# A change to a kernel

A Trainium2 kernel in raw Bass. Each change is traced through the code before it is run; then its result is given, and at the end why.

## The inputs

From the reference program:

~~~python
D_MODEL = 1024
BATCH = 1
SEQ = 512
DEPTH = 2
N_MIX_HEADS = 16
HEAD_DIM = D_MODEL // N_MIX_HEADS
N_HEADS_DIL = 6
DILATED_PAIRS = ((128, 1), (512, 4), (2048, 16))
N_HEADS_DIFF = 4
DIFF_QK_DIM = HEAD_DIM // 2
N_HEADS_SB = 6
D_MIX = (N_HEADS_DIL + N_HEADS_DIFF + N_HEADS_SB) * HEAD_DIM
IN_SIZES = (N_HEADS_DIL * HEAD_DIM,) * 3 + (N_HEADS_DIFF * 2 * DIFF_QK_DIM,) * 2 + (N_HEADS_DIFF * HEAD_DIM,) + (N_HEADS_SB * HEAD_DIM,) * 3
D_IN = sum(IN_SIZES)
D_FF = 2816
Q_BLOCK = 128
NORM_EPS = 1e-6
N_NORMS = 6
D_MIX_2 = D_MODEL
HG_WIDTH = D_MIX_2 // 2
HG_HEAD_DIM = 128
HG_HEADS = HG_WIDTH // HG_HEAD_DIM
HG_CHUNK = 64
NSA_WIDTH = D_MIX_2 - HG_WIDTH
NSA_HEAD_DIM = 64
NSA_HEADS = NSA_WIDTH // NSA_HEAD_DIM
NSA_KV_GROUPS = 2
NSA_HPG = NSA_HEADS // NSA_KV_GROUPS
CMP_BLOCK = 32
CMP_STRIDE = 16
CMP_HIDDEN = 128
SLC_BLOCK = 64
SLC_TOPK = 16
SLC_LOCAL = 2
WINDOW = 512
Q_BLOCK_2 = 64
N_BUCKETS = 32
MAX_DISTANCE = 128
ALPHA = (2.0 * DEPTH) ** 0.25
def setup_inputs(seed=0):
    out = dict(first_inputs(seed))
    for name, value in second_inputs(seed + 1).items():
        if name != "x":
            out[name + "_2"] = value
    return out
def setup_inputs(seed=0):
    import zlib
    import numpy as np
    out = dict(_drawn_inputs(seed))
    spreads = {}
    factors = {'diff_subln_gain': 3.321,
     'hg_lb_param_2': 4.544,
     'hg_norm_w_2': 8.0,
     'cmp_pos_k_2': 64.0,
     'cmp_pos_v_2': 47.011,
     'rel_bias_2': 8.0}
    for name, (base, spread) in spreads.items():
        noise = np.random.default_rng([zlib.crc32(name.encode()), seed]).standard_normal(out[name].shape)
        drawn = base * np.exp(spread * noise) if base else spread * noise
        out[name] = __import__('jax').numpy.asarray(drawn.astype(out[name].dtype))
    for name, factor in factors.items():
        out[name] = (out[name] * factor).astype(out[name].dtype)
    return out
~~~

## The kernel

This version passes the check below. Parts that the changes do not touch are left out, as marked.

~~~python
from contextlib import ExitStack
import math
import numpy as np
import concourse.bass as bass
from concourse import mybir
F32 = mybir.dt.float32
F32R = mybir.dt.float32r
BF16 = mybir.dt.bfloat16
ALU = mybir.AluOpType
ACT = mybir.ActivationFunctionType
AX_X = mybir.AxisListType.X
P = 128
S = 512
# ... lines 14 to 34 left out
NSA = 8
# ... lines 36 to 50 left out
def build(nc, t):
    ctx = ExitStack()
    with ctx:
        bank = [ctx.enter_context(nc.psum_tensor(f"bank{i}", [P, 512], F32)) for i in range(8)]
# ... lines 55 to 68 left out
        mats = at("mats", 26112, [P, 7, P])
# ... lines 70 to 135 left out
        o_taken = sem("o_taken")
        z_ready = sem("z_ready")
        z_abs = sem("z_abs")
# ... lines 139 to 151 left out
        early_out = sem("early_out")
# ... lines 153 to 212 left out
        onesD, blk64, negL, ident, negones = (mats[:, i, :] for i in (MEAN, HEAD_MEAN, NEG_FROM, IDENT, NEG1))
        def slot_sem(eng, n, i=0, per=0):
            eng.wait_ge(slot_in[n % NSLOT], i * (16 * per // NSLOT) + 16 * (n // NSLOT + 1))
        def landed(eng, n, i=0, per=0):
# ... lines 217 to 234 left out
        def product(eng, out, n, c0, c1, hi, lo, first, last, per=0):
# ... lines 236 to 239 left out
        def load(eng, n, src, width, i=0, per=0):
# ... lines 241 to 259 left out
        def hi(eng, n, width=WIDE, i=0, per=0):
# ... lines 261 to 270 left out
        def lo(eng, n, width=WIDE, i=0, per=0):
# ... lines 272 to 286 left out
        def add_squares(eng, r, m, i=0, per=0):
# ... lines 288 to 304 left out
        def pe_stat_out(eng, r, before, after, into):
            eng.wait_ge(sq_used, 8 * r + 7 + 2)
            eng.matmul(bank[6][:, :], onesD, acc, start=True, stop=False, skip_group_check=True)
            keep_warm(eng, before, into, S // 2)
            eng.wait_ge(sq_ready, 8 * r + 8)
            eng.matmul(bank[6][:, :], onesD, sq[:, 1, :], start=False, stop=True,
                       skip_group_check=True).then_inc(stat_ready, 1)
            keep_warm(eng, after, into)
        def pe_stat_in(eng, p, columns=False):
            eng.wait_ge(xsq_summed, p + 1)
            if columns:
                for tile in range(NT):
                    eng.matmul(bank[3][:, tile:tile + 1], acc[:, tile * P:(tile + 1) * P],
                               onesD[:, 0:1], start=True, stop=True, skip_group_check=True)
            eng.matmul(bank[6][:, :], onesD, acc, start=True, stop=True).then_inc(stat_ready, 1)
        def act_root(eng, q, eps, on=6):
            if on == 6:
                eng.wait_ge(stat_ready, q + 1)
            else:
                eng.wait_ge(sq_used, 8 * q + 8 + 2)
            eng.activation(lnv, bank[on][:, :], ACT.Ln, bias=eps).then_inc(ln_ready, 1)
            eng.wait_ge(ln_ready, q + 1)
            eng.activation(rs, lnv, ACT.Exp, scale=-0.5).then_inc(rs_ready, 1)
        def act_split(eng, xr, gains, fourth):
            for m in range(KD):
                if m == 4:
                    hi(eng, fourth)
                eng.wait_ge(x_ready, xr + m + 1)
                eng.activation(hH[:, m, :], xT[:, m, :], ACT.Copy, scale=gains[:, m:m + 1]).then_inc(h_hi, 1)
                eng.activation(yT[:, m, :], xT[:, m, :], ACT.Square).then_inc(xsq_ready, 1)
        def rest(eng, h0, m, gains):
            eng.wait_ge(h_hi, h0 + m + 1)
            if gains is None:
                eng.tensor_tensor(hL[:, m, :], xT[:, m, :], hH[:, m, :], ALU.subtract).then_inc(h_ready, 1)
            else:
                eng.scalar_tensor_tensor(hL[:, m, :], xT[:, m, :], gains[:, m:m + 1], hH[:, m, :],
                                         ALU.mult, ALU.subtract).then_inc(h_ready, 1)
        def scaled(eng, n, m, g):
            eng.scalar_tensor_tensor(yT[:, m, :], yT[:, m, :], g[:, m:m + 1], rs,
                                     ALU.mult, ALU.mult).then_inc(t_ready, 1)
        def moved(eng, n, m, b):
            eng.wait_ge(t_ready, n + m + 1)
            if b is None:
                eng.tensor_tensor(xT[:, m, :], xT[:, m, :], yT[:, m, :], ALU.add).then_inc(x_ready, 1)
            else:
                eng.tensor_scalar(xT[:, m, :], yT[:, m, :], b[:, m:m + 1], None, ALU.add).then_inc(x_ready, 1)
        def vector_lo(eng, n):
            eng.wait_ge(w_hi, n + 1)
            eng.wait_ge(w_lo, n)
            h, l = parts_of(n)
            eng.tensor_tensor(l, ring[:, n % NSLOT, :], h, ALU.subtract).then_inc(w_lo, 1)
        def dve_post(eng, q, n, g, third, h0=None, gains=None, b=None):
            vector_lo(eng, third)
            eng.wait_ge(rs_ready, q + 1)
            scaled(eng, n, 0, g)
            for m in range(KD + 1):
                if m < KD:
                    moved(eng, n, m, b)
                if m + 1 < KD:
                    scaled(eng, n, m + 1, g)
                if m >= 1 and h0 is not None:
                    rest(eng, h0, m - 1, gains)
            vector_lo(eng, third + 1)
        THIRD_BANKS = (4, 5)
        JOINT_BANKS = (0, 2, 1)
        def joint_of(eng, n, h0, banks):
            landed(eng, n + len(banks) - 1)
            for kc in range(KD):
                eng.wait_ge(h_hi, h0 + kc + 1)
                for u, b in enumerate(banks):
                    high, low = (v[:, kc * P:(kc + 1) * P] for v in parts_of(n + u))
                    eng.matmul(bank[b][:, :], high, hH[:, kc, :], start=(kc == 0), stop=False, skip_group_check=True)
                    eng.matmul(bank[b][:, :], low, hH[:, kc, :], start=False, stop=False, skip_group_check=True)
                eng.wait_ge(h_ready, h0 + kc + 1)
                for u, b in enumerate(banks):
                    mm = eng.matmul(bank[b][:, :], parts_of(n + u)[0][:, kc * P:(kc + 1) * P], hL[:, kc, :],
                                    start=False, stop=(kc == KD - 1), skip_group_check=True)
                    if kc == KD - 1:
                        mm.then_inc(slots_done, 1)
        def keep_warm(eng, times, into, columns=S):
            for _ in range(times):
                eng.matmul(bank[into][:, 0:columns], ident, mats[:, 0:columns // P, :], start=True, stop=True,
                           skip_group_check=True)
# ... lines 388 to 393 stand in the diff
                eng.wait_ge(sq_used, 8 * r + 9)
                if t:
                    eng.wait_ge(half_root, 1)
                eng.matmul(bank[6][:, at], onesD, acc[:, at], start=True, stop=False, skip_group_check=True)
                return
            if t:
                eng.wait_ge(sq_ready, 8 * r + 8)
            else:
                eng.wait_ge(half_sq, 1)
            eng.matmul(bank[6][:, at], onesD, sq[:, 1, at], start=False, stop=True,
                       skip_group_check=True).then_inc((half_stat, stat_ready)[t], 1)
        def pe_down_halves(eng, n, r, free):
            m = KD - 1
            free(eng, m)
            def part(s, t, between={}):
                at = HALVES[t]
                for b in range(DOWN[s]):
                    kc = sum(DOWN[0:s]) + b
                    if b in between:
                        between[b]()
                    mm = product(eng, bank[HALF_BANKS[t]][:, at], n + s, b * P, (b + 1) * P,
                                 guH[:, kc, at], guL[:, kc, at], kc == 0, kc == KF - 1)
                return mm
            landed(eng, n)
            part(0, 0)
            part(0, 1).then_inc(slots_done, 1)
            landed(eng, n + 1)
            part(1, 0)
            landed(eng, n + 2)
            part(2, 0, {5: lambda: pe_half_stat(eng, r, 0, False)}).then_inc(half_y, 1)
            part(1, 1, {2: lambda: pe_half_stat(eng, r, 0, True)}).then_inc(slots_done, 1)
            part(2, 1, {5: lambda: pe_half_stat(eng, r, 1, False)}).then_inc(slots_done, 1)
        def pe_enter_halves(eng, n, h0, banks, r):
            def piece(u, kc, t):
                at = HALVES[t]
                a, b = (v[:, kc * P:(kc + 1) * P] for v in parts_of(n + u))
                out, x, y = bank[banks[u]][:, at], hH[:, kc, at], hL[:, kc, at]
# ... lines 431 to 436 stand in the diff
                    if u == 0:
                        eng.wait_ge(half_hi, kc + 1)
                        eng.wait_ge(half_lo, kc + 1)
# ... lines 440 to 445 stand in the diff
                for u in range(3):
                    mm = piece(u, kc, 1 if kc < SPLIT else 2)
                    if kc == KD - 1:
                        mm.then_inc(slots_done, 1)
        def pe_ffn(eng, c, n0, h0, free, stat=None, norm=None, halves=None):
            def slot(i, k, u, per=0, banks=None):
                n = n0 + 2 * k + u
                landed(eng, n, i, 4)
                out = bank[k + 2 * u if banks is None else banks[u]]
                for kc in range(KD):
                    mm = product(eng, out[:, :], n, kc * P, (kc + 1) * P,
                                 hH[:, kc, :], hL[:, kc, :], kc == 0, kc == KD - 1, per)
                mm.then_inc(slots_done, 1)
            eng.wait_ge(g_free, KF * c + 2)
            if n0:
                joint_of(eng, n0, h0, JOINT_BANKS)
            slot(0, 1, 1)
            if stat is not None:
                pe_stat_in(eng, stat)
                for u in range(2):
                    slot(1, 0, u, 4, THIRD_BANKS)
                eng.wait_ge(g_scaled, KF * c + 2)
                eng.wait_ge(gsteps, 3 * KF * c + 2)
                for u in range(2):
                    slot(1, 1, u, 4)
            with eng.Fori(1 if stat is None else 2, KF // 2) as i:
                for k in range(2):
                    eng.wait_ge(g_free, i * 2 + (KF * c + k + 1))
                    for u in range(2):
                        slot(i, k, u, 4)
            n1 = n0 + 2 * KF
            def down(m, i=0, per=0, first=False):
                free(eng, m, i, per)
                kc = 0
                within = () if norm is None else pe_within(norm)
                for s, tiles_ in enumerate(DOWN):
                    n = n1 + 3 * m + s
                    landed(eng, n, i, 3 * per)
                    for b in range(tiles_):
                        if within and (m, kc) == (6, 6):
                            within[0](eng)
                        if within and (m, kc) == (7, KF - 2):
                            within[1](eng)
                        if first and kc in (0, KF - 2, KF - 1):
                            eng.wait_ge(g_free, KF * (c + 1) + 2 - (2, 1, 0)[(0, KF - 2, KF - 1).index(kc)])
                        mm = product(eng, bank[4 + m % 2][:, :], n, b * P, (b + 1) * P,
                                     guH[:, kc, :], guL[:, kc, :], kc == 0, kc == KF - 1)
                        kc += 1
                    mm.then_inc(slots_done, 1)
            down(0, first=True)
            down(1)
            with eng.Fori(0, 3 if norm is None and halves is None else 2) as i:
                down(2, i, 2)
                down(3, i, 2)
            if halves is not None:
                down(6)
                pe_down_halves(eng, n1 + 3 * (KD - 1), halves, free)
            if norm is not None:
                down(6)
                down(7)
        def rms_free(q):
            def wait(eng, m, i=0, per=0):
                if 8 * q + m >= 2:
                    eng.wait_ge(sq_ready, i * per + (8 * q + m - 1))
                    eng.wait_ge(y_done, i * per + (8 * q + m + 1))
            return wait
        def ln_free(q):
            def wait(eng, m, i=0, per=0):
                eng.wait_ge(y_done, i * per + (8 * q + m + 1))
            return wait
        def act_y(eng, r, n1, per_tile, m, i=0, per=0):
            eng.wait_ge(slots_done, i * (per * per_tile) + (n1 + per_tile * (m + 1)))
            eng.wait_ge(sq_used, i * per + (8 * r + m + 1))
            eng.activation(sq[:, m % 2, :], bank[4 + m % 2][:, :], ACT.Square).then_inc(sq_ready, 1)
        def dve_y(eng, r, m, i=0, per=0):
            add_squares(eng, r, m, i, per)
            dst = yT[:, m, :] if per == 0 else yT[:, bass.ds(i * per + m, 1), :].rearrange("p a s -> p (a s)")
            eng.tensor_copy(dst, bank[4 + m % 2][:, :]).then_inc(y_done, 1)
        def dve_ys(eng, r, halves=False):
# ... lines 525 to 573 left out
        def act_silu(eng, c, n0, stat=None):
# ... lines 575 to 653 left out
        def act_down(eng, n1, take, within=None, halves=False):
# ... lines 655 to 675 left out
        def act_ffn(eng, c, r, n0, q, halves=False):
# ... lines 677 to 735 left out
        def pe_proj_T(eng, n0, a, z, banks, h0=None, stat=None):
# ... lines 737 to 780 left out
        def pe_proj_N(eng, n0, banks, w=512, per=(2, 2, 2, 2), taken=None, after={}, between={}):
# ... lines 782 to 801 left out
        def dve_proj_N(eng, n0, banks, dst, w=512, slots=4, scale=None, order=range(NT)):
# ... lines 803 to 814 left out
        prob = [sc.take(S) for _ in range(4)]
# ... lines 816 to 842 left out
        def pe_soft(eng):
# ... lines 844 to 859 left out
            def turn(u):
# ... lines 861 to 863 left out
                for g in range(2):
# ... lines 865 to 867 left out
                    for j in range(i + 1):
                        mm = eng.transpose(bank[TURNED[g]][:, j * P:(j + 1) * P],
                                           prob[(first_map[u] + g) % PR][:, j * P:(j + 1) * P], ident)
                    mm.then_inc(p_turn, 1)
            def pv(pair):
                eng.wait_ge(p_back, 2 * NT * (pair + 1))
                if pair:
                    eng.wait_ge(o_taken, pair)
                for j in range(NT):
                    for g in range(2):
                        h = 2 * pair + g
                        mm = eng.matmul(bank[HEADS_OUT][g * DH:(g + 1) * DH, j * P:S],
                                        V1[:, j, h * DH:(h + 1) * DH], probT[:, g, j, j * P:S],
                                        start=(j == 0), stop=(j == NT - 1), skip_group_check=True)
# ... lines 882 to 905 left out
        def dve_soft(eng):
# ... lines 907 to 926 left out
            def take(pair):
                b = bank[HEADS_OUT][:, :]
                if pair < DIL // 2:
                    eng.wait_ge(o_hi, pair + 1)
                    eng.tensor_tensor(OUT_L[pair], b, OUT_H[pair], ALU.subtract).then_inc(o_taken, 1)
                else:
                    n = pair - DIL // 2
                    eng.wait_ge(d_rs, 2 * n + 2)
                    eng.scalar_tensor_tensor(dfull[:, n, :], b, subg, lnv, ALU.mult, ALU.mult).then_inc(o_taken, 1)
# ... lines 936 to 950 left out
                        if k >= PR:
                            eng.wait_ge(p_turn, 2 * (maps[k - PR][0] + 1))
                        eng.tensor_tensor_reduce(prob[k % PR][:, 0:w], bank[k % 4][:, 0:w],
                                                 tab1[:, 2 * pair + g, S - w:S], 1.0, 3.0e38, ALU.add, ALU.min,
                                                 stat[:, k % PR:k % PR + 1]).then_inc(p_max, 1)
                if 1 <= u <= len(units):
                    post(u - 1)
        def act_soft(eng):
            def back(u):
                pair, i = units[u]
                for g in range(2):
                    eng.wait_ge(p_turn, 2 * u + g + 1)
                    if pair and i == 0:
                        eng.wait_ge(o_ready, pair)
                    eng.activation(probT[:, g, 0:i + 1, i * P:(i + 1) * P],
                                   bank[TURNED[g]][:, 0:(i + 1) * P].rearrange("p (j s) -> p j s", j=i + 1),
                                   ACT.Copy).then_inc(p_back, 1)
            def take(pair):
                eng.wait_ge(o_ready, pair + 1)
                b = bank[HEADS_OUT][:, :]
                if pair < DIL // 2:
                    eng.activation(OUT_H[pair], b, ACT.Copy).then_inc(o_hi, 1)
                else:
                    if pair > DIL // 2:
                        eng.wait_ge(d_sum, pair - DIL // 2)
                    eng.activation(dsq, b, ACT.Square).then_inc(d_sq, 1)
            def root(n):
                eng.wait_ge(d_sum, n + 1)
                if n:
                    eng.wait_ge(o_taken, DIL // 2 + n)
                eng.activation(lnv, bank[3 + 3 * n][:, :], ACT.Ln, bias=EPS_RMS).then_inc(d_rs, 1)
                eng.wait_ge(d_rs, 2 * n + 1)
                eng.activation(lnv, lnv, ACT.Exp, scale=-0.5).then_inc(d_rs, 1)
            for u in range(len(units) + LAG + 1):
                if u < len(units):
                    w = (units[u][1] + 1) * P
                    for k in range(first_map[u], len(maps)):
                        if maps[k][0] != u:
                            break
                        eng.wait_ge(p_max, k + 1)
                        eng.activation(prob[k % PR][:, 0:w], prob[k % PR][:, 0:w], ACT.Exp, scale=-1.0,
                                       bias=stat[:, k % PR:k % PR + 1],
                                       accum_out=stat[:, 16 + k % PR:17 + k % PR]).then_inc(p_exp, 1)
                if LAG <= u < len(units) + LAG:
                    back(u - LAG)
                if late_done(u) is not None:
                    hi(eng, late_slot(late_done(u) + 2))
                if u - LAG >= NT and (u - LAG) % NT == 0:
                    take((u - LAG) // NT - 1)
                if u - LAG == NT * (DIL // 2 + 1) + 1:
                    root(0)
            root(1)
        def pool_diff(eng):
            for n in range(2):
                m = DIL // 2 + n
                eng.wait_ge(o_taken, m + 1)
                eng.tensor_copy(OUT_H[m], dfull[:, n, :]).then_inc(d_out, 1)
                eng.wait_ge(d_out, 2 * n + 1)
                eng.tensor_tensor(OUT_L[m], dfull[:, n, :], OUT_H[m], ALU.subtract).then_inc(d_out, 1)
        def zcols(a, c0, c1):
            return (c0 - 384, c1 - 384) if a == 3 else (c0, c1)
        Z_ORDER = (0, 1, 3, 2)
        def zb(h, a):
            return bank[3 * (h % 2) + [0, 1, 2, 1][a]]
        def z_pair(eng, pair, parts=(0, 1, 3, 2)):
            heads = (2 * pair, 2 * pair + 1)
            if pair:
                eng.wait_ge(z_w, 8 * pair)
            for a in parts:
                c0, c1 = zcols(a, a * P, S)
                for h in heads:
                    lo = (h % 2) * DH
                    eng.matmul(zb(h, a)[:, c0:c1], projT[lo:lo + DH, KC + pair, a * P:(a + 1) * P],
                               projT[lo:lo + DH, QC + pair, a * P:S], start=(a != 3), stop=False,
                               skip_group_check=True)
                for h in heads:
                    mm = eng.matmul(zb(h, a)[:, c0:c0 + P], matsb[:, 0, :], matsb[:, 1, :],
                                    start=False, stop=True, skip_group_check=True)
                    if a == 2:
# ... lines 1030 to 1035 stand in the diff
                        c0, c1 = zcols(a, b * P, S)
                        for part in (spH, spL):
                            mm = eng.matmul(zb(h, a)[:, c0:c1], negR[:, 0 if a == b else 1, :],
                                            part[:, h % 2, triangle(b):triangle(b) + (NT - b) * P],
                                            start=False, stop=True, skip_group_check=True)
                mm.then_inc(z_cum, 1)
            def pv(pair):
                eng.wait_ge(z_w, 8 * (pair + 1))
                eng.wait_ge(o_taken, 5 + pair)
                for a in range(NT):
                    for h in (2 * pair, 2 * pair + 1):
                        lo = (h % 2) * DH
                        mm = eng.matmul(bank[7][lo:lo + DH, a * P:S],
                                        V1[:, a, 640 + h * DH:640 + (h + 1) * DH],
                                        wts[:, h % 2, triangle(a):triangle(a) + (NT - a) * P],
                                        start=(a == 0), stop=(a == NT - 1), skip_group_check=True)
                        if a == NT - 1:
                            mm.then_inc(z_pv, 1)
            for pair in range(SB // 2):
                if pair:
                    z_pair(eng, pair)
                    pv(pair - 1)
                pe_early1(eng, 2 * pair)
                cum(2 * pair)
                pe_early1(eng, 2 * pair + 1, (0, 1))
                cum(2 * pair + 1)
                pe_early1(eng, 2 * pair + 1, (2, 3, 4))
            pv(SB // 2 - 1)
            for m in range(SB, KD):
                pe_early1(eng, m)
        def dve_stick(eng):
            def take(pair):
                eng.wait_ge(o_hi, DIL // 2 + pair + 1)
                eng.tensor_tensor(OUT_L[5 + pair], bank[7][:, :], OUT_H[5 + pair],
                                  ALU.subtract).then_inc(o_taken, 1)
            def softplus(h, a):
                c0, c1 = zcols(a, a * P, S)
                sp = softp[:, h % 2, triangle(a):triangle(a) + c1 - c0]
                eng.scalar_tensor_tensor(sp, zb(h, a)[:, c0:c1], 0.0, sp, ALU.max, ALU.add).then_inc(z_sp, 1)
            for h in range(SB):
                eng.wait_ge(z_ready, h + 1)
                eng.wait_ge(z_ln, h + 1)
                if h >= 2:
                    eng.wait_ge(z_cum, h - 1)
                softplus(h, Z_ORDER[0])
                for n, b in enumerate(Z_ORDER):
                    if n + 1 < NT:
                        softplus(h, Z_ORDER[n + 1])
                    sp, high, low = (v[:, h % 2, triangle(b):triangle(b) + (NT - b) * P] for v in (softp, spH, spL))
                    eng.wait_ge(z_sp, 4 * h + n + 1)
                    eng.tensor_copy(high, sp).then_inc(z_parts, 1)
                    eng.wait_ge(z_parts, 8 * h + 2 * n + 1)
                    eng.tensor_tensor(low, sp, high, ALU.subtract).then_inc(z_parts, 1)
                if h >= 2 and h % 2:
                    take(h // 2 - 1)
            take(2)
        def act_stick(eng):
            def first(h):
                eng.wait_ge(z_ready, h + 1)
                if h:
                    eng.wait_ge(z_ln, h)
                for a in range(NT):
                    c0, c1 = zcols(a, a * P, S)
                    t0 = triangle(a)
                    eng.activation(absz[:, t0:t0 + c1 - c0], zb(h, a)[:, c0:c1], ACT.Abs).then_inc(z_abs, 1)
                eng.wait_ge(z_abs, 4 * (h + 1))
                eng.activation(absz, absz, ACT.Exp, scale=-1.0).then_inc(z_exp, 1)
                eng.wait_ge(z_exp, h + 1)
                if h >= 2:
                    eng.wait_ge(z_parts, 8 * (h - 1))
                eng.activation(softp[:, h % 2, :], absz, ACT.Ln, bias=1.0).then_inc(z_ln, 1)
            def weights(h):
                eng.wait_ge(z_cum, h + 1)
                if h >= 2:
                    eng.wait_ge(z_pv, h - 1)
                for a in range(NT):
                    c0, c1 = zcols(a, a * P, S)
                    t0 = triangle(a)
                    eng.activation(wts[:, h % 2, t0:t0 + c1 - c0], zb(h, a)[:, c0:c1], ACT.Exp).then_inc(z_w, 1)
# ... lines 1115 to 1136 left out
        def pe_tile(eng, out, n0, per, m, made, parts_h, parts_l, qs=None):
# ... lines 1138 to 1150 left out
        A1_MADE = [(o_taken, 3), None, None, (d_out, 2), (d_out, 4)]
        B1_MADE = [(o_taken, 6), (o_taken, 7), (o_taken, 8)]
        def pe_early1(eng, m, qs=None):
            if m:
                eng.wait_ge(early_out, m)
# ... lines 1156 to 1158 left out
        def act_early1(eng, m):
            eng.wait_ge(*tile_end(n_out, A1, m, 0))
            eng.activation(early[:, m, :], bank[6][:, :], ACT.Copy).then_inc(early_out, 1)
# ... lines 1162 to 1168 left out
        def act_out1(eng):
            for m in range(KD):
# ... lines 1171 to 1174 left out
                if m in (1, 3, 5, 7):
                    hi(eng, n_out + A1 + 2 + (1, 3, 5, 7).index(m))
        def dve_out1(eng):
# ... lines 1178 to 1184 left out
            eng.wait_ge(early_out, KD)
# ... lines 1186 to 1206 left out
        def start_layer(block):
            names = sorted(nsem, key=lambda name: nsem[name].num)
            cuts = [0] + [names.index([n for n in names if n in found][k]) for k in (3, 6, 9)] + [len(names)]
# ... lines 1210 to 1220 left out
            def _(sp):
                clear(sp, 0)
            @block.scalar
            def _(act):
                clear(act, 1)
            @block.vector
            def _(dve):
                clear(dve, 2)
            @block.gpsimd
            def _(pool):
                clear(pool, 3)
        onehot, rb, rows8 = mix[0:33, 0:640], mix[0:33, 640:648], mix[0:8, 648:1288]
        def bias_table(first, count, step):
            return bass.AP(tensor=t["spread"].tensor, offset=first * 640 + P - 1,
                           ap=[[NSA * 640 - 1, P], [step * 640, count], [1, S]])
# ... lines 1236 to 1238 left out
        def pe_first(eng):
            def high(n, kc, v, first=False):
                return eng.matmul(bank[JOINT_BANKS[n]][:, :], parts_of(n)[0][:, kc * P:(kc + 1) * P], v[:, kc, :],
                                  start=first, stop=False, skip_group_check=True)
            def low(n, kc):
                return eng.matmul(bank[JOINT_BANKS[n]][:, :], parts_of(n)[1][:, kc * P:(kc + 1) * P], hH[:, kc, :],
                                  start=False, stop=(kc == KD - 1), skip_group_check=True)
# ... lines 1246 to 1269 left out
        with nc.Block() as block:
            @block.sync
            def _(sp):
# ... lines 1273 to 1277 left out
                sp.dma_start(mats[:, :, :], t["mats"]).then_inc(par_in, 16)
# ... lines 1279 to 1283 left out
                sp.dma_start(t["spread"], t["row"].unsqueeze(0).broadcast_to([P, NSA, 640])).then_inc(bias_out, 16)
                slot_sem(sp, 4)
            @block.tensor
            def _(pe):
                pe_first(pe)
            @block.scalar
            def _(act):
# ... lines 1291 to 1304 left out
            def _(dve):
# ... lines 1306 to 1314 left out
                dve.tensor_copy(matsb[:, 0, :], ident)
                dve.tensor_copy(matsb[:, 1, :], mats[:, MASK, :])
# ... lines 1317 to 1319 left out
            def _(pool):
# ... lines 1321 to 1343 left out
        for layer in range(DEPTH):
            with nc.Block() as block:
                @block.sync
                def _(sp):
# ... lines 1348 to 1362 left out
                def _(pe):
# ... lines 1364 to 1376 left out
                def _(act):
# ... lines 1378 to 1397 left out
                def _(dve):
# ... lines 1399 to 1437 left out
                def _(pool):
# ... lines 1439 to 1452 left out
        tab2 = mix[:, forget_at:forget_at + NSA * S].rearrange("p (h s) -> p h s", h=NSA)
# ... lines 1454 to 1565 left out
        def pe_compress(eng):
# ... lines 1567 to 1569 left out
            for kind, (w1, src) in enumerate(((w1k, winK), (w1v, winV))):
                for i in range(16):
                    mm = eng.matmul(bank[0][:, kind * 64:kind * 64 + 2 * NCMP], w1[:, i, :], src[:, i, :],
                                    start=(i == 0), stop=(i == 15), skip_group_check=True)
            mm.then_inc(c_hid, 1)
        def pe_compress_out(eng):
            eng.wait_ge(c_act, 1)
            for g in range(2):
                eng.matmul(bank[6][g * DH:(g + 1) * DH, 0:NCMP], w2k, chid[:, 0, g * NCMP:(g + 1) * NCMP],
                           start=True, stop=True, skip_group_check=True)
            for r in range(4):
                g = r % 2
                mm = eng.matmul(bank[7][32 * r:32 * r + NCMP, 0:DH], chid[:, 1, g * NCMP:(g + 1) * NCMP], w2v,
                                start=True, stop=True, skip_group_check=True)
# ... lines 1584 to 1608 left out
        def pe_turn(eng, j, kcs=range(KD)):
# ... lines 1610 to 1619 left out
        def pe_hgrn_turn(eng):
            eng.wait_ge(f_act, 8)
            for h in range(HG):
                for b in range(NT):
                    mm = eng.transpose(bank[K_BANKS[h]][:, b * P:(b + 1) * P], kN[:, b, h * P:(h + 1) * P], ident)
                mm.then_inc(k_turn, 1)
        def pe_hgrn_suffix(eng):
# ... lines 1627 to 1630 left out
            for b in range(3):
                eng.matmul(bank[SUF_BANKS[b]][:, :], mats[:, AFTER, :], LF[:, b, :],
# ... lines 1633 to 1677 left out
        def pe_hgrn(eng):
# ... lines 1679 to 1681 left out
            def scores(u):
# ... lines 1683 to 1687 left out
                for l in range(LEVELS):
# ... lines 1689 to 1695 left out
                    for k, q, w in tiles:
                        eng.matmul(out[k:k + QUART, at + q:at + q + w], KL[:, u % 2, l, k:k + QUART],
                                   QR[:, u % 2, l, q:q + w], start=True, stop=True, skip_group_check=True)
                for k in range(0, P, QUART):
                    mm = eng.matmul(bank[3][k:k + QUART, 3 * P + k:3 * P + k + QUART],
                                    kT[:, h, b * P + k:b * P + k + QUART],
                                    projT[:, HQ + h, b * P + k:b * P + k + QUART], start=True, stop=True,
                                    skip_group_check=True)
# ... lines 1704 to 1721 left out
            def output(u):
# ... lines 1723 to 1729 left out
                mm = eng.matmul(o, HV[:, b, h * P:(h + 1) * P], scs[:, u % 2, :], start=True,
                                stop=(b == 0), skip_group_check=True)
                if b:
                    n = 3 * h + b - 1
                    eng.wait_ge(st_ready, n + 1)
                    mm = eng.matmul(o, ST[:, n % 4, :], QI[:, u % 4, :], start=False, stop=True,
                                    skip_group_check=True)
# ... lines 1737 to 1833 left out
                            eng.wait_ge(u_ready, n + 1)
                            if n >= 4:
                                eng.wait_ge(ho_ready, (n - 4) // 3 * NT + (n - 4) % 3 + 2)
                            if b == 0:
                                eng.tensor_copy(ST[:, n % 4, :], bank[7][:, 0:P]).then_inc(st_ready, 1)
                            else:
                                eng.wait_ge(st_ready, n)
                                eng.scalar_tensor_tensor(ST[:, n % 4, :], ST[:, (n - 1) % 4, :],
                                                         E[:, u % 2, 1023:1024], bank[7][:, 0:P],
                                                         ALU.mult, ALU.add).then_inc(st_ready, 1)
                if u >= 8 and u % NT == 0:
                    dve_head_out(eng, u // NT - 2)
        def pool_hgrn(eng):
            def gated(h, part):
                full = projT[:, HGT + h, :]
                if part == 0:
                    eng.wait_ge(hout, h + 1)
                    eng.wait_ge(silu_g, 4)
                    eng.tensor_tensor(full, tmp[:, h % 2, :], full, ALU.mult).then_inc(hmix, 1)
                elif part == 1:
                    eng.wait_ge(hmix, 3 * h + 1)
                    eng.tensor_copy(guH[:, HQ + h, :], full).then_inc(hmix, 1)
                else:
                    eng.wait_ge(hmix, 3 * h + 2)
                    eng.tensor_tensor(guH[:, HGT + h, :], full, guH[:, HQ + h, :], ALU.subtract).then_inc(hmix, 1)
            eng.wait_ge(k_back, 4)
            for u in range(HU + 1):
                if late2_done(u) is not None:
                    n = n_in2 + T2_SLOT[T2_EARLY + late2_done(u)] + 2
                    lo(eng, n, width(n))
                if u >= 9 and (u - 9) % NT < 3:
                    gated((u - 9) // NT, (u - 9) % NT)
            for u in range(HU + 1, HU + 8):
                if (u - 9) % NT < 3:
                    gated((u - 9) // NT, (u - 9) % NT)
        sc.at = both_at
        pslot = [sc.take(4 * S).rearrange("p (w g s) -> p w g s", w=2, g=2) for _ in range(2)]
        pslot.append(mix[:, span_at:span_at + 4 * S].rearrange("p (w g s) -> p w g s", w=2, g=2))
        probS = sc.take(4096)
        probC = projT[:, KCM:KCM + 2, :]
        pslot_c = sc.take(4 * P).rearrange("p (r m n) -> p r m n", r=2, m=2)
        st3 = sc.take(64)
        least, sums, recip = ([st3[:, 6 * (3 * k + r):6 * (3 * k + r) + 6] for r in range(3)] for k in range(3))
        pT = [probS.rearrange("p (w j s) -> p w j s", w=2, j=NT), yflat.rearrange("p (w j s) -> p w j s", w=2, j=NT)]
        NU = 4 * NT
        CMP, SLC, WIN = range(3)
        MADE = ((CMP, 0), (SLC, 1), (CMP, 1), (SLC, 0), (WIN, 1), (WIN, 0))
        READ = ((SLC, 1), (CMP, 0), (CMP, 1), (SLC, 0), (WIN, 1), (WIN, 0))
        WRITTEN = (2, 3, 3, 4, 5, 6)
        FREED = (3, 1, 3, 4, 5, 6)
        def cw(i):
            return 8 * i + 7
        def cmp_slot(u, g):
            hp, i = divmod(u, NT)
            at = 64 * (i % 2) + 32 * g
            return pslot_c[:, hp % 2, i // 2, at:at + cw(i)]
        def score_bank(w, g, m):
            if w == CMP:
                return bank[4][:, 64 * g:64 * g + m]
            return bank[2 * (w - 1) + g][:, 0:m]
        def pe_nsa(eng):
            eng.wait_ge(tp_free, 13)
            eng.wait_ge(dec_exp, 2 * HU)
            eng.wait_ge(a_mask, A_MASKS * HU)
            eng.wait_ge(hout, HG - 1)
            def scores(u):
                hp, i = divmod(u, NT)
                n = (i + 1) * P
                if i == 0:
                    eng.wait_ge(tp_free, 13 + hp)
                for o, (w, g) in enumerate(MADE):
                    lo = g * DH
                    keys = (kcmp[lo:lo + DH, 0:cw(i)], projT[lo:lo + DH, KSL, 0:n], projT[lo:lo + DH, KWI, 0:n])[w]
                    if u:
                        eng.wait_ge(p_max, 6 * (u - 1) + FREED[o])
                    if w == CMP and g == 1:
                        eng.wait_ge(s_ready, 6 * u + 1)
                    eng.matmul(score_bank(w, g, cw(i) if w == CMP else n), projT[lo:lo + DH, NQ + hp, i * P:(i + 1) * P],
                               keys, start=True, stop=True).then_inc(s_ready, 1)
            def turn(u, w):
# ... lines 1914 to 1919 stand in the diff
                    if i >= 2 and w == WIN:
                        eng.wait_ge(p_back, 4 * u + g + 1)
                    for j in range(i + 1):
                        mm = eng.transpose(bank[5 + g][:, (at + j) * P:(at + j + 1) * P],
                                           pslot[u % 3][:, w - 1, g, j * P:(j + 1) * P], ident)
                    mm.then_inc(p_turn, 1)
            def turn_cmp(hp):
                eng.wait_ge(c_norm, 4 * hp + 4)
                for m in range(2):
                    mm = eng.transpose(bank[4][:, (2 + m) * P:(3 + m) * P], pslot_c[:, hp % 2, m, :], ident)
                mm.then_inc(c_turn, 1)
            def pv(hp):
                eng.wait_ge(p_back, 16 * (hp + 1))
                eng.wait_ge(c_back, hp + 1)
                eng.wait_ge(early_out, EARLY_BEFORE[hp])
                o = bank[7]
                for w in range(2):
                    for j in range(NT):
                        for g in range(2):
                            lo = g * DH
                            eng.matmul(o[lo:lo + DH, j * P:S], vg[:, j, w * P + lo:w * P + lo + DH],
                                       pT[g][:, w, j, j * P:S], start=(w == 0 and j == 0), stop=False,
                                       skip_group_check=True)
                for i in (0, 2, 1, 3):
                    if i == 1:
                        mm.then_inc(c_half, 1)
                        eng.wait_ge(c_half, hp + 1)
                    for g in range(2):
                        lo, row = g * DH, 64 * (i % 2) + 32 * g
                        mm = eng.matmul(o[lo:lo + DH, i * P:(i + 1) * P], vcmp[row:row + cw(i), 0:DH],
                                        probC[row:row + cw(i), hp % 2, i // 2 * P:(i // 2 + 1) * P], start=False,
                                        stop=(i == NT - 1), skip_group_check=True)
                mm.then_inc(o_ready, 1)
            scores(0)
            pe_hgrn_last(eng)
            scores(1)
            pe_early2(eng, 0, (0, 1, 2))
            eng.wait_ge(hout, HG)
            for u in range(NU):
                if u + 2 < NU:
                    scores(u + 2)
                if u % NT == NT - 1:
                    turn_cmp(u // NT)
                turn(u, SLC)
                if u % NT < 2:
                    turn(u, WIN)
                if u and u % NT == 0:
                    pv(u // NT - 1)
                if u == 0:
                    pe_early2(eng, 0, (3,))
                if u == 1:
                    eng.wait_ge(early_out, 1)
                    eng.matmul(bank[7][:, :], onesD, early2(0), start=True, stop=True).then_inc(mean_out, 1)
                if u in EARLY2_AT:
                    pe_early2(eng, EARLY2_AT.index(u) + 1)
                if u % NT >= 2:
                    turn(u, WIN)
            pv(NSA // 2 - 1)
        EARLY2_AT = (2, 6, 7, 10, 11, 14, 15)
        guess = sq[:, 1, :]
        EARLY_BEFORE = [1 + sum(u < 4 * (hp + 1) for u in EARLY2_AT) for hp in range(NSA // 2)]
        A2 = B2 = 4
        A2_MADE = [(hmix, 3 * h + 3) for h in range(HG)]
        B2_MADE = [(o_taken, 1 + hp) for hp in range(NSA // 2)]
        def early2(m):
            return early[:, m, :] if m < 4 else early_more[:, m - 4, :]
        def pe_early2(eng, m, qs=None):
            if m == 1:
                eng.wait_ge(mean_kept, 1)
            elif m:
                eng.wait_ge(early_out, m)
            elif qs[0] == 0:
                eng.wait_ge(hrs, 2 * HG - 1)
            for k, hp in enumerate(range(3)):
                if m == 1 + sum(u < 4 * (hp + 1) for u in EARLY2_AT):
                    eng.wait_ge(o_taken, hp + 1)
            pe_tile(eng, bank[7][:, :], n_out2, A2, m, A2_MADE, [guH[:, HQ + h, :] for h in range(HG)],
                    [guH[:, HGT + h, :] for h in range(HG)], qs)
        def dve_early2(eng, m):
            eng.wait_ge(*tile_end(n_out2, A2, m, 0))
            eng.scalar_tensor_tensor(early2(m), xT[:, m, :], ALPHA, bank[7][:, :],
                                     ALU.mult, ALU.add).then_inc(early_out, 1)
        def dve_early2_mid(eng, m):
# ... lines 2003 to 2005 left out
            eng.wait_ge(early_out, m + 1)
# ... lines 2007 to 2044 left out
        def dve_nsa(eng):
# ... lines 2046 to 2049 left out
            def post(u):
# ... lines 2051 to 2063 left out
                for w in (SLC, WIN):
# ... lines 2065 to 2073 left out
            def take(hp):
                eng.wait_ge(o_hi, hp + 1)
                eng.tensor_tensor(hL[:, HG + hp, :], bank[7][:, :], hH[:, HG + hp, :], ALU.subtract).then_inc(o_taken, 1)
            for u in range(NU + 2):
                if u < NU:
# ... lines 2079 to 2098 left out
                if u == NU + 1:
                    back_cmp(NSA // 2 - 1)
                if u == 0:
                    dve_head_out(eng, HG - 1)
                if u - 2 in EARLY2_AT:
                    dve_early2(eng, EARLY2_AT.index(u - 2) + 1)
                if 1 <= u <= NU:
# ... lines 2106 to 2108 left out
                if u - 2 in EARLY2_AT:
                    dve_early2_mid(eng, EARLY2_AT.index(u - 2) + 1)
                if u >= 6 and (u - 2) % NT == 0:
                    take((u - 2) // NT - 1)
            take(NSA // 2 - 1)
        def act_nsa(eng):
# ... lines 2115 to 2134 left out
            for u in range(NU + 2):
                if u < NU:
# ... lines 2137 to 2148 left out
                if 1 <= u <= NU:
                    back(u - 1)
                if u in (4, 9, 13):
                    hi(eng, n_out2 + 2 + (4, 9, 13).index(u))
        def dve_sum(eng, q, n1, per_tile, m, i=0, per=0):
# ... lines 2154 to 2163 left out
        def add_output(eng, m, i=0, per=0):
# ... lines 2165 to 2171 left out
        def pe_within(q):
            def shift(eng):
                eng.wait_ge(acc_steps, OUT_SUMS + SHIFT)
                eng.matmul(bank[6][:, :], onesD, acc, start=True, stop=True,
                           skip_group_check=True).then_inc(shift_ready, 1)
            def sums(eng):
# ... lines 2178 to 2181 left out
                eng.matmul(bank[6][:, :], onesD, acc if q == 0 else yT[:, KD - 2, :], start=True, stop=False,
                           skip_group_check=True)
                eng.wait_ge(c_sum, 7 * q + 7)
                eng.matmul(bank[7][:, :], onesD, sqsum, start=True, stop=False, skip_group_check=True)
            return shift, sums
        def pe_layer_norm(eng, q, joint=True):
            if joint:
                keep_warm(eng, 1, 3, S // 2)
            eng.wait_ge(y_done, 8 * q + 8 + 2)
            eng.matmul(bank[6][:, :], onesD, yT[:, KD - 1, :], start=False, stop=True,
                       skip_group_check=True).then_inc(e_ready, 1)
            eng.wait_ge(c_sq, 8 * q + 8)
            eng.matmul(bank[7][:, :], onesD, sq[:, 0, :], start=False, stop=True,
                       skip_group_check=True).then_inc(v_ready, 1)
            if joint:
                keep_warm(eng, 4, 3)
# ... lines 2198 to 2236 left out
        def dve_ln(eng, q, g, last=False):
# ... lines 2238 to 2262 left out
        def act_square(eng, q, m):
            if q == 0:
                eng.wait_ge(y_done, m + 3)
            else:
                eng.wait_ge(c_ready, CENTERED.index(m) + 1)
# ... lines 2268 to 2272 left out
        def act_ln(eng, q, b, third, last=False):
# ... lines 2274 to 2302 left out
        for layer in range(DEPTH):
# ... lines 2304 to 2306 left out
            with nc.Block() as block:
                @block.sync
                def _(sp):
# ... lines 2310 to 2340 left out
                def _(pe):
# ... lines 2342 to 2366 left out
                def _(act):
# ... lines 2368 to 2414 left out
                def _(dve):
# ... lines 2416 to 2450 left out
                def _(pool):
# ... lines 2452 to 2467 left out
def constants():
# ... lines 2469 to 2477 left out
    mats = np.zeros((7, P, P), np.float32)
    mats[0] = -1.0
    mats[1] = 1.0 / D
    mats[2] = (j // DH == k // DH) / DH
    mats[3] = -1.0 * (j >= k)
    mats[4] = np.eye(P)
    mats[5] = j > k
    mats[6] = np.where(j >= k, -BIG, 0.0)
    return table1, np.ascontiguousarray(mats.transpose(1, 0, 2))
# ... lines 2487 to 2509 left out
def laid_out(x, norm_gains, w_ffn_gate, w_ffn_up, w_ffn_down, w_in, w_out, diff_lambda, diff_subln_gain, **second):
    a = {}
    a["xT"] = x[0].T.reshape(KD, P, S).transpose(1, 0, 2)
    a["table1"], a["mats"] = constants()
# ... lines 2514 to 2563 left out
def laid_out_2(a, w_in_2, hg_lb_param_2, hg_norm_w_2, cmp_pos_k_2, cmp_w1_k_2, cmp_w2_k_2, cmp_pos_v_2,
# ... lines 2565 to 2567 left out
    a["bias_rows"] = np.concatenate([onehot, np.concatenate([rel_bias_2, np.ones((1, NSA), np.float32)])], 1)
# ... lines 2569 to 2593 left out
def kernel(**inputs):
# ... lines 2595 to 2600 left out
    t["spread"] = nc.dram_tensor("spread", (P, NSA, 640), F32).ap()
    t["row"] = nc.dram_tensor("row", (NSA, 640), F32).ap()
# ... lines 2603 to 2607 left out
~~~

## The check

Each version is built for the chip and then run in the instruction-level simulator with its race detector on. The run must end, and the outputs must be finite and agree with the reference within bounds. A version can fail by a data race, a semaphore race, a deadlock, NaN or inf, wrong values, a read of memory that it has not written, or a refusal by the build. The simulator fills memory that was never written with NaN and refuses most reads of bytes that still belong to an earlier tile. The race detector takes semaphore waits and drains, with what follows from them, as order. Queue order serves between TensorE's matmuls and transposes, except in the row-tile case below; on another engine it does not order a compute instruction's write after an earlier compute instruction's read, whatever the distance. It also counts as data races, when nothing orders them, two engines on one PSUM bank and 32-partition quadrant, reads included; two matmuls from different row tiles of one tiling mode into one bank and quadrant; and two Pool instructions in which different Q7 cores both read or both write the same 16 partitions, the cores being counted from each operand's start partition. A wait on an engine's compute instruction covers its earlier compute instructions. Most reads of SBUF or PSUM bytes last written under another tensor's name are refused, padding included.

## Change 1, to the kernel above

~~~diff
--- before.py
+++ after.py
@@ -388,6 +388,7 @@
         HALVES = (slice(0, S // 2), slice(S // 2, S), slice(0, S))
         SPLIT = 3
         HALF_BANKS = (5, 3)
+        WARM_BANK = 7
         def pe_half_stat(eng, r, t, squared):
             at = HALVES[t]
             if not squared:
@@ -431,6 +432,7 @@
                 eng.matmul(out, a, x, start=(kc == 0 and t == 0), stop=False, skip_group_check=True)
                 eng.matmul(out, a, y, start=False, stop=False, skip_group_check=True)
                 return eng.matmul(out, b, x, start=False, stop=(kc == KD - 1), skip_group_check=True)
+            keep_warm(eng, 3, WARM_BANK, S // 2)
             for u in range(3):
                 landed(eng, n + u)
                 for kc in range(SPLIT):
@@ -440,6 +442,7 @@
                     piece(u, kc, 0)
                     if (u, kc) == (0, 1):
                         pe_half_stat(eng, r, 1, True)
+            keep_warm(eng, 4, WARM_BANK, S // 2)
             for kc in range(KD):
                 eng.wait_ge(h_hi, h0 + kc + 1)
                 eng.wait_ge(h_ready, h0 + kc + 1)
@@ -1030,6 +1033,8 @@
                         mm.then_inc(z_ready, 1)
         def pe_stick(eng):
             def cum(h):
+                if h == 0:
+                    keep_warm(eng, 6, 2, S // 2)
                 for n, b in enumerate(Z_ORDER):
                     eng.wait_ge(z_parts, 8 * h + 2 * n + 2)
                     for a in range(b + 1):
@@ -1914,6 +1919,10 @@
                 i = u % NT
                 at = 2 * (w - 1) if i < 2 else 0
                 for g in range(2):
+                    if u == NU - 2 and w == WIN and g == 0:
+                        for _ in range(12):
+                            eng.matmul(bank[4][:, P:2 * P], ident, mats[:, 0, :], start=True, stop=True,
+                                       skip_group_check=True)
                     eng.wait_ge(p_norm, 4 * u + 2 * (w - 1) + g + 1)
                     if u and w == SLC:
                         eng.wait_ge(p_back, 4 * (u - 1) + (2 * g + 2 if (u - 1) % NT < 2 else g + 3))
~~~

### Trace

1. The diff, hunk by hunk.
 - Hunk 1 adds the constant `WARM_BANK = 7`.
 - Hunk 2 adds, in `pe_enter_halves`, three matmuls of 256 columns into bank 7, columns 0:256.
 - Hunk 3 adds four more of the same after the split pieces.
 - Hunk 4 adds six matmuls into bank 2, columns 0:256, at the head of `cum(0)`.
 - Hunk 5 adds, in `turn` for u = 14, w = WIN, g = 0, twelve matmuls into bank 4, columns 128:256.
 - No semaphore, tag or allocation changes.

2. Operands. `keep_warm` uses `ident` as stationary and `mats[:, 0:2, :]` as moving, 256 columns, fp32 into PSUM. Both come from the `mats` DMA in the first block, and `onesD` from the same tensor is already read by earlier PE work. Hunk 5 uses `mats[:, 0, :]`, 128 columns into 128 columns. Shapes and memories are legal.

3. Hunks 2 and 3: is bank 7 in use there? The neighbouring FFN writes banks 0 to 3 and `THIRD_BANKS` (4, 5). The down part uses 4 and 5, `HALF_BANKS` are 5 and 3, and the statistic goes to 6. The joint banks passed in are not printed at the call, but `JOINT_BANKS` is (0, 2, 1). Bank 7 is next printed in `pv` of the stick part, with `start=(a == 0)`, on the same PE queue. `act_root` with `on` other than 6 would read another bank; its calls are left out. The printed lines show no conflict; the unseen call stays open.

4. Hunk 4: which data does bank 2 hold at `cum(0)`? `zb(h, a)` is `bank[3 * (h % 2) + [0, 1, 2, 1][a]]`. For h = 0, a = 2 this is bank 2, and `zcols(2, 256, 512)` gives columns 256:512. `z_pair` for pair 0 must precede `pe_stick`'s first `cum`, because the loop calls it only `if pair`. So bank 2 holds head 0's live logits, and the six writes cover its other half, columns 0:256. No live byte is overwritten, but bank and bits remain to be checked.

5. Who reads bank 2 then? After `z_ready` reaches 1, ScalarE in `first(0)` runs `eng.activation(absz..., zb(h, a)[:, c0:c1], ACT.Abs)` with a = 2. After `z_ln` reaches 1, VectorE runs `softplus(0, 2)`, the last entry of `Z_ORDER` (0, 1, 3, 2), also reading bank 2. The warm matmuls write all four quadrants of that bank.

6. Does any wait put the warm matmuls after those reads? The order on PE is `pe_early1(eng, 0)`, then `cum(0)`: the six matmuls, and only then `eng.wait_ge(z_parts, 8 * h + 2 * n + 2)`, the first trip asking for 2. Inside `pe_early1(0)` there is no `early_out` wait since m = 0, and `A1_MADE` asks at most `o_taken` 3, `d_out` 2 and `d_out` 4. `d_out` 4 follows Pool's wait for `o_taken` 5, a count reached in `dve_soft`. None needs an instruction of `dve_stick`, whose own `o_taken` increments come later. Some body lines of `pe_early1` and `pe_tile` are left out; slot waits concern weights split by hi/lo work, and the printed `dve_stick` contains no such split. So `softplus(0, 2)` is not ordered with the six writes.

7. Does disjoint column use save it? The Trainium skill's PSUM page says a collision is by bank and 32-partition quadrant, whatever the columns, and that a TensorE write beside a VectorE or ScalarE read raises it. The columns do not help.

8. A second consequence: `keep_warm` has `start=True`. By the same page that clears the has-written bits of the whole 2 KiB bank. The a = 2 logits then have clear bits, and the first `cum` matmul into `zb(0, 2)` with `start=False` (a = 2, b = 2 or 3) overwrites them instead of adding. The weights of head 0 for that block would come out wrong even under a lucky schedule, since `weights` exponentiates this bank.

9. Hunk 5: bank 4 holds compressed scores in columns 0:128 and turned data in 256:512. Could a reader overlap? `turn_cmp(3)` is issued at u = 15, later. `pv(2)` at u = 12 waited `c_back` 3. The `scores(15)` in bank 4 were issued at u = 13. `turn(14, SLC)` has already waited `p_norm` 58, and `post(14)` apparently runs in `dve_nsa`'s trip 15, after trip 15's score reads; those lines are partly left out. Scores use complete start/stop groups, so cleared bits lose nothing. This looks ordered, as far as printed.

10. Weighing. The stick part holds two faults: an unordered PE write against VectorE and ScalarE reads of bank 2, and lost logits through cleared bits. The race is met first, while the block runs; the wrong values would appear only at the final comparison. The forecast is a data race on PSUM bank 2, with wrong values behind it.

Verdict before the run: it fails with a data race (chance of passing: 3 in 100).

### Result

The version failed with a data race.

~~~text
PsumBankConflict: PSUM bank conflict (core 0): PE WRITE(bank2) and the earlier Activation READ(bank2) both use PSUM bank 2, partitions 0-31, and nothing orders them: the earlier instruction is Activation instruction #284 and engine PE is only synchronized with Activation instructions through #281.
Prior Instruction I-4173 : ACT Activation out=[dt.float32@mix_73_set+20416:[[25552, 128], [1, 256]]] in=[dt.float32@bank2_set+256:[[512, 128], [1, 256]], 0, 1, 0] func=ActivationFunctionType.Abs  update:S[z_abs]++1
Current Instruction I-2472 :  PE Matmult out=[dt.float32@bank2_set:[[512, 128], [1, 256]]] in=[dt.float32@mats_58_set:[[896, 128], [1, 256]], dt.float32@mats_58_set+512:[[896, 128], [1, 128]]] start_tensor_calc=True stop_tensor_calc=True tile_size=(128, 128) tile_position=(0, 0) 
~~~

## Trying a fix

Steps 5 to 7 found it. I-2472 is a warm matmul of `cum(0)` into bank 2; I-4173, Activation #284, is an `ACT.Abs` read there, while PE knows Activation only through #281. Because of step 8's cleared bits the patch takes a bank holding no logits: bank 7, after `o_taken` 5.

~~~diff
--- before.py
+++ after.py
@@ -1035,5 +1035,6 @@
             def cum(h):
                 if h == 0:
-                    keep_warm(eng, 6, 2, S // 2)
+                    eng.wait_ge(o_taken, 5)
+                    keep_warm(eng, 6, WARM_BANK, S // 2)
                 for n, b in enumerate(Z_ORDER):
                     eng.wait_ge(z_parts, 8 * h + 2 * n + 2)
~~~

Bank 7 holds no logits, and `pv(0)` restarts it on the same queue. `o_taken` 5 follows `d_rs` 4, hence the softmax part's ScalarE and VectorE reads; the first stick `take` needs `pv` first. The wait should not deadlock, since `d_out` 4 already needs that count. Left-out users of bank 7 and the unseen readers around hunks 2, 3 and 5 remain the risk, which seems small. Chance of passing: 85 in 100.

The patched version passed the check.

The pass confirms that bank 7 behind `o_taken` 5 is accepted and that hunks 2, 3 and 5 pass together with it; no run tested any of them alone, and nothing was run on a chip. The patch cures the fault and keeps all six warm matmuls. It gives up only filling before `o_taken` 5, a count that `pe_early1(eng, 0)` likely needs already through `d_out` 4.

## Why change 1 failed

The deciding rule is the one in the check and on the PSUM page of the Trainium skill: bank and quadrant count, reads included. Before the change, the first write of `cum(0)` into bank 2 came at b = 3, a = 2, behind `z_parts` 6. VectorE issues `softplus(0, 2)` ahead of that count, and its wait for `z_ln` 1 puts all four Abs reads earlier still.

By the same page overlapping accesses on a chip raise `PSUM_COLLISION` and give wrong reads. Apart from timing, `start=True` clears the written bits of the whole bank, so a wait alone, with bank 2 kept, would have left the lost logits in place; that was not run.

The trace in hindsight. The forecast of a data race was right. Step 4 fixed the bank, step 5 named the readers, step 6 found no wait, and step 7 applied the rule. The message names the Abs read; the VectorE pair of step 5 was not reported. Step 6 leaned partly on left-out bodies of `pe_early1` and `pe_tile`, and the message settles its ScalarE side. Step 3 left a call site open and step 9 rested on left-out VectorE lines; both sets of matmuls remain in the patched version, so the check accepts them there. The cleared bits of step 8 never showed in a run, and the patched version no longer has them in bank 2.

To carry over. When filler matmuls are added to a PE stream, list every read or write by another engine in the target bank and quadrants that no wait orders with them, and every value there that a later matmul must still add to: unused columns protect neither against a bank conflict nor against `start=True` clearing the bank's written bits.
